# A change to a kernel

A Trainium2 kernel in raw Bass. Each change is traced through the code before it is run; then its result is given, and at the end why.

## The inputs

From the reference program:

~~~python
D_MODEL = 1024
BATCH = 1
SEQ = 256
DEPTH = 2
CHUNK = 64
QBLK = 128
N_ATTN_HEADS = 8
ATTN_HEAD_DIM = 64
N_IDX_HEADS = 8
IDX_HEAD_DIM = 64
TOPK_MAX = 256
N_GLA_HEADS = 4
GLA_HEAD_K = 64
GLA_HEAD_V = 128
GLA_GATE_RANK = 16
GLA_GATE_TAU = 16.0
D_FF = 2816
PLE_DIM = 256
EPS = 1e-6
ATTN_W = N_ATTN_HEADS * ATTN_HEAD_DIM
IDX_Q_W = N_IDX_HEADS * IDX_HEAD_DIM
GLA_K_W = N_GLA_HEADS * GLA_HEAD_K
GLA_V_W = N_GLA_HEADS * GLA_HEAD_V
SPLIT_SIZES = (ATTN_W, ATTN_W, ATTN_W, IDX_Q_W, IDX_HEAD_DIM, N_IDX_HEADS,
               GLA_K_W, GLA_K_W, GLA_V_W, GLA_V_W, GLA_GATE_RANK, D_MODEL, D_MODEL)
W_IN = 5720
kernel_name = "hybrid_dsa_gla_macaron_ple"
_drawn_inputs = setup_inputs
def setup_inputs(seed: int = 0) -> dict:
    key = jax.random.key(seed)
    ks = jax.random.split(key, 24)
    nrm = lambda k, shape, fan: jax.random.normal(k, shape, jnp.float32) * (fan ** -0.5)
    gain = lambda k, shape: 1.0 + 0.01 * jax.random.normal(k, shape, jnp.float32)
    L = DEPTH
    return {
        "x": jax.random.normal(ks[0], (BATCH, SEQ, D_MODEL), jnp.float32),
        "p": jax.random.normal(ks[1], (DEPTH, BATCH, SEQ, PLE_DIM), jnp.float32),
        "w_in": nrm(ks[2], (L, D_MODEL, W_IN), D_MODEL),
        "gla_gate_w2": nrm(ks[3], (L, GLA_GATE_RANK, GLA_K_W), GLA_GATE_RANK),
        "gla_gate_b": 0.1 * jax.random.normal(ks[4], (L, GLA_K_W), jnp.float32),
        "gla_norm": gain(ks[5], (L, GLA_HEAD_V)),
        "w_branch_a": nrm(ks[6], (L, ATTN_W, D_MODEL), ATTN_W),
        "w_branch_b": nrm(ks[7], (L, GLA_V_W, D_MODEL), GLA_V_W),
        "w_out": nrm(ks[8], (L, D_MODEL, D_MODEL), D_MODEL),
        "norm_ff1": gain(ks[9], (L, D_MODEL)),
        "norm_mix": gain(ks[10], (L, D_MODEL)),
        "norm_ff2": gain(ks[11], (L, D_MODEL)),
        "norm_ple": gain(ks[12], (L, D_MODEL)),
        "ff1_w_gate": nrm(ks[13], (L, D_MODEL, D_FF), D_MODEL),
        "ff1_w_up": nrm(ks[14], (L, D_MODEL, D_FF), D_MODEL),
        "ff1_w_down": nrm(ks[15], (L, D_FF, D_MODEL), D_FF),
        "ff2_w_gate": nrm(ks[16], (L, D_MODEL, D_FF), D_MODEL),
        "ff2_w_up": nrm(ks[17], (L, D_MODEL, D_FF), D_MODEL),
        "ff2_w_down": nrm(ks[18], (L, D_FF, D_MODEL), D_FF),
        "ple_w_proj": nrm(ks[19], (L, PLE_DIM, D_MODEL), PLE_DIM),
        "ple_w_gate": nrm(ks[20], (L, D_MODEL, D_MODEL), D_MODEL),
        "norm_final": gain(ks[21], (D_MODEL,)),
    }
def setup_inputs(seed=0):
    import zlib
    import numpy as np
    out = dict(_drawn_inputs(seed))
    spreads = {}
    factors = {'gla_gate_b': 3.043,
     'gla_norm': 8.0,
     'norm_ff1': 4.909,
     'norm_mix': 3.511,
     'norm_ff2': 8.0,
     'norm_ple': 8.0,
     'norm_final': 5.49}
    for name, (base, spread) in spreads.items():
        noise = np.random.default_rng([zlib.crc32(name.encode()), seed]).standard_normal(out[name].shape)
        drawn = base * np.exp(spread * noise) if base else spread * noise
        out[name] = __import__('jax').numpy.asarray(drawn.astype(out[name].dtype))
    for name, factor in factors.items():
        out[name] = (out[name] * factor).astype(out[name].dtype)
    return out
~~~

## The kernel

This version passes the check below. Parts that the changes do not touch are left out, as marked.

~~~python
from contextlib import ExitStack
import numpy as np
import concourse.bass as bass
from concourse import mybir
F32 = mybir.dt.float32
F32R = mybir.dt.float32r
ACT = mybir.ActivationFunctionType
ALU = mybir.AluOpType
AX_X = mybir.AxisListType.X
P = 128
EPS = 1e-6
N_FF = 11
FF1 = 0
MIX = 3 * N_FF
AV, SMALL, IQ, GQ, GK, AQ, AK, GV, GR = MIX, MIX + 2, MIX + 3, MIX + 5, MIX + 6, MIX + 7, MIX + 9, MIX + 11, MIX + 13
MGA, MGB, BRA, BRB, WOUT = MIX + 15, MIX + 19, MIX + 23, MIX + 25, MIX + 27
FF2 = WOUT + 4
PROJ = FF2 + 3 * N_FF
PGATE = PROJ + 1
CHUNKS = PGATE + 4
# ... lines 21 to 26 stand in the diff
LO_PLACE = 128
MOVING_PLACE = 192
BEFORE_HB = 96
TURNS = CHUNKS // SLOTS
assert CHUNKS % SLOTS == 0
# ... lines 32 to 43 left out
BANK_OF = {j: i % MIX_BANKS for i, j in enumerate(JOBS[:JOBS.index("mg0")])}
# ... lines 45 to 51 left out
FILLED_JOBS = [j for j in JOBS if not j.startswith(BY_CHUNK) and j not in ("ya1", "ya3", "yb1", "yb3")]
FILLS = [sum(1 for j in FILLED_JOBS if BANK_OF[j] == b) for b in range(MIX_BANKS)]
FILL_OF = {j: sum(1 for i in FILLED_JOBS[:n + 1] if BANK_OF[i] == BANK_OF[j]) for n, j in enumerate(FILLED_JOBS)}
STEPS = [(qt, r, m) for qt in range(2) for m in range(2) for r in range(2)]
# ... lines 56 to 62 stand in the diff
        def sb(name, shape, dt=F32):
            line = 16
            held = ctx.enter_context(nc.sbuf_tensor(name, [*shape[:-1], -(-shape[-1] // line) * line], dt))
            return held[(slice(None),) * (len(shape) - 1) + (slice(0, shape[-1]),)]
        def sem(name):
            return ctx.enter_context(nc.semaphore(name))
        psum = ctx.enter_context(nc.psum_tensor("psum", [P, 8, 512], F32))
        bank = [psum[:, b, :] for b in range(8)]
        sb("lead", [P, 96])
        x = sb("x", [P, 8, T])
        raw = sb("raw", [P, SLOTS, 2048])
        w_hi = sb("w_hi", [P, SLOTS, 2048], F32R)
        sb("before_w_lo", [P, LO_PLACE // 4])
        w_lo = sb("w_lo", [P, SLOTS, 2048], F32R)
        sb("before_hA", [P, (MOVING_PLACE - LO_PLACE) % 512 // 4])
        hA = [sb(f"hA_{part}", [P, 8, T], F32R) for part in ("hi", "lo")]
# ... lines 79 to 81 left out
        consts = sb("consts", [P, P + 6 * 64 + 512])
        silu = sb("silu", [P, 512])
        hidden = sb("hidden", [P, 2, 512])
        rb = sb("rb", [P, T])
        total = sb("total", [P, T])
        diag = sb("diag", [P, 2, P])
        ones = sb("ones", [P, P])
# ... lines 89 to 91 left out
        gate_sum, gate_act, up_sum, gated_up = (gates[:, 2 * i:2 * i + 2, :] for i in range(4))
# ... lines 93 to 98 left out
        squared = silu[:, :].rearrange("p (c t) -> p c t", t=T)
# ... lines 100 to 103 left out
        gains = sb("gains", [P, 5, 8])
# ... lines 105 to 120 left out
        with ExitStack() as over:
            over.enter_context(nc.sbuf_tensor("before_hB", [P, BEFORE_HB], F32))
            hB = [over.enter_context(nc.sbuf_tensor(f"hB_{part}", [P, 8, T], F32R)) for part in ("hi", "lo")]
            hid = [over.enter_context(nc.sbuf_tensor(f"hid_{part}", [P, 22, T], F32R)) for part in ("hi", "lo")]
        relu = sb("relu", [P, 2, 512])
# ... lines 126 to 141 left out
        qlev = sb("qlev", [P, 512])
        klev = sb("klev", [P, 512])
        qdec = sb("qdec", [P, 512])
        amat = sb("amat", [P, 2, 512])
# ... lines 146 to 151 stand in the diff
        reset = consts[:, P + 6 * 64:P + 6 * 64 + 512]
        def both(t):
            return t.unsqueeze(1).to_broadcast([P, 2, t.shape[-1]])
        def high(pair):
            return psum[:, pair:pair + 2, 0:T]
        landed = [sem(f"landed{s}") for s in range(SLOTS)]
        hi_ready = [sem(f"hi_ready{s}") for s in range(SLOTS)]
        lo_ready = [sem(f"lo_ready{s}") for s in range(SLOTS)]
        chunk_done = [sem(f"chunk_done{s}") for s in range(SLOTS)]
# ... lines 161 to 167 stand in the diff
        p_landed = sem("p_landed")
        w2_zeroed = sem("w2_zeroed")
        half_ready = sem("half_ready")
        ones_ready = sem("ones_ready")
        x_done = sem("x_done")
# ... lines 173 to 175 left out
        sq_added = sem("sq_added")
# ... lines 177 to 182 left out
        gate_scaled = sem("gate_scaled")
        silu_done = sem("silu_done")
        up_scaled = sem("up_scaled")
        hidden_done = sem("hidden_done")
        hidden_hi = sem("hidden_hi")
        hidden_lo = sem("hidden_lo")
        acc_ready = sem("acc_ready")
        p_hi = sem("p_hi")
# ... lines 191 to 196 stand in the diff
        tile_hi = sem("tile_hi")
        last_squares = sem("last_squares")
        final_scaled = sem("final_scaled")
        out_ready = sem("out_ready")
# ... lines 201 to 227 left out
        pe_ticks, dve_ticks, pool_ticks, sp_ticks = (sem(f"{e}_ticks") for e in ("pe", "dve", "pool", "sp"))
        START = 1
        def start_counts(eng, sems):
            for s in sems:
                eng.sem_inc(s, START)
        def wait_stands_alone(eng, ticks):
            eng.sem_inc(ticks, 1)
        def turn(L, n, g=0):
            return n % SLOTS, L * TURNS + n // SLOTS + g + 1
        def wait_drained(eng, L, job):
            eng.wait_ge(drained[BANK_OF[job]], L * PER_BANK[BANK_OF[job]] + INDEX_OF[job] + 1 + START)
        def wait_filled(eng, L, job):
            eng.wait_ge(filled[BANK_OF[job]], L * FILLS[BANK_OF[job]] + FILL_OF[job])
        def wait_free(eng, L, job):
            eng.wait_ge(drained[BANK_OF[job]], L * PER_BANK[BANK_OF[job]] + INDEX_OF[job] + START)
        def of_norm(L, k, pair):
            return (L * 4 + k) * 4 + pair
        def piece(i):
            return slice(512 * i, 512 * i + 512)
        block = ctx.enter_context(nc.Block())
        @block.sync
# ... lines 249 to 266 stand in the diff
                sp.dma_start(gnorm[:, :], a["gla_norm"][L].rearrange("(o n) -> o n", o=1).to_broadcast([P, P])
                             ).then_inc(layer_landed, 16)
                for n in range(SLOTS, CHUNKS if last else CHUNKS + SLOTS):
                    chunk(L, n)
                    if n == FF2 + 8:
                        sp.wait_ge(hidden_lo, L * 22 + 12)
                        wait_stands_alone(sp, sp_ticks)
                        sp.dma_start(p_in, a["p"][L]).then_inc(p_landed, 16)
            for i in range(4):
# ... lines 276 to 287 stand in the diff
                sp.wait_ge(out_ready, i + 1)
                sp.dma_start(out[:, 2 * i:2 * i + 2, :], final[:, 2 * i:2 * i + 2, :]).then_inc(stored, 16)
            sp.wait_ge(stored, 64)
        @block.tensor
        def _(pe):
            def operands(L, n, g=0):
                s, t = turn(L, n, g)
                pe.wait_ge(lo_ready[s], t + START)
                return s
# ... lines 297 to 300 left out
            def by_columns(s, o, h):
                wh, wl = (w[:, s, :].rearrange("p (k n) -> p k n", n=256) for w in (w_hi, w_lo))
                for c in range(2):
                    for k in range(8):
                        mm = three(o[:, c * T:(c + 1) * T], wh[:, k, c * P:(c + 1) * P], wl[:, k, c * P:(c + 1) * P],
                                   h[0][:, k, :], h[1][:, k, :], k == 0, k == 7)
                mm.then_inc(chunk_done[s], 1)
            def pairs(s, first, h, c, ks):
                wh, wl = (w[:, s, :].rearrange("p (k n) -> p k n", n=256) for w in (w_hi, w_lo))
                for k in ks:
                    mm = three(bank[first + c][:, 0:T], wh[:, k, c * P:(c + 1) * P], wl[:, k, c * P:(c + 1) * P],
                               h[0][:, k, :], h[1][:, k, :], k == 0, k == 7)
                return mm
            def by_pairs(s, first, h):
                pairs(s, first, h, 0, range(8))
                pairs(s, first, h, 1, range(8)).then_inc(chunk_done[s], 1)
            def by_tokens(s, o, h, ks, first, last, ahead=None):
# ... lines 318 to 324 left out
                return mm.then_inc(chunk_done[s], 1)
            def token_sums(L, k, b):
                pe.wait_ge(sq_added, of_norm(L, k, 4) + START)
                for t in range(2):
                    mm = pe.matmul(bank[b][:, T + t:T + t + 1], total[:, t * P:(t + 1) * P], ones[:, 0:1], start=True, stop=True)
                mm.then_inc(sums_done, 1)
            def spread(L, k, b):
                pe.wait_ge(diag_done, L * 4 + k + 1)
                pe.matmul(bank[b][:, 0:T], ones[:, :], diag[:, :, :].rearrange("p a t -> p (a t)"), start=True, stop=True
                          ).then_inc(rb_sum, 1)
            def ffn(L, off, f, h):
                F = L * 22 + f * 11
                k = 2 * f
                s = operands(L, off) if f else turn(L, off)[0]
                for m in range(4):
                    if f == 0 and m < 3:
                        pe.wait_ge(piece_lo, L * 3 + m + 1)
                    elif f == 0:
                        operands(L, off)
                    pe.wait_ge(h_ready, of_norm(L, k, m + 1))
# ... lines 345 to 362 stand in the diff
                    for u in range(8):
                        m, k = divmod(8 * c + u, 22)
                        if m == 0 and k == 0:
                            pe.wait_ge(hidden_lo, F + 10)
                            pe.wait_ge(rb_ready, L * 4 + 2 * f + 1)
                        if m == 0 and k == 20:
                            pe.wait_ge(hidden_lo, F + 11)
                        if m >= 2 and k == 0:
                            pe.wait_ge(x_done, L * 16 + 8 * f + m - 1)
                        for i in range(2):
                            mm = three(bank[DOWN_BANKS[m] + i][:, 0:T], wh[:, u, i * P:(i + 1) * P], wl[:, u, i * P:(i + 1) * P],
# ... lines 374 to 376 left out
                    mm.then_inc(chunk_done[s], 1)
            def mix(L):
# ... lines 379 to 399 left out
                def tiles_ready(k):
                    if k % 2 == 0:
                        pe.wait_ge(h_ready, of_norm(L, 1, k // 2 + 1))
                av = lambda t: bank[BANK_OF[f"av{t}"]]
                by_tokens(operands(L, AV), av, hA, range(0, 4), True, False, tiles_ready)
                token_sums(L, 1, 6)
                by_tokens(operands(L, AV + 1), av, hA, range(4, 8), False, True, tiles_ready)
                spread(L, 1, 6)
                chunk(SMALL, "small")
                chunk(IQ, "iq0")
# ... lines 410 to 416 stand in the diff
                for j in range(0, 8, 2):
                    if j < 4:
                        wait_drained(pe, L, f"iq{j // 2}")
# ... lines 420 to 422 left out
                pe.wait_ge(layer_landed, (L + 1) * 64)
                wait_free(pe, L, "glog")
                for c in range(2):
                    mm = pe.matmul(bank[BANK_OF["glog"]][:, c * T:(c + 1) * T], w2[:, c * P:(c + 1) * P], ikT[0:24, 1, :],
# ... lines 427 to 519 left out
                def gla_out(t):
# ... lines 521 to 529 left out
                    for pair in range(2):
                        for c in chunks:
                            at = (2 * pair + t) * P + 64 * (c % 2)
# ... lines 533 to 578 left out
                for i in range(4):
# ... lines 580 to 584 left out
                    if i == 0:
# ... lines 586 to 589 left out
                        mm.then_inc(chunk_done[s], 1)
                        continue
                    if i == 3:
                        pe.wait_ge(x_done, L * 16 + 5)
                    by_pairs(s, first, hB)
            def embed(L):
                s = operands(L, PROJ)
                pe.wait_ge(p_lo, L + 1)
                wh, wl = (w[:, s, :].rearrange("p (k n) -> p k n", n=1024) for w in (w_hi, w_lo))
                for m in range(8):
                    for k in range(2):
                        mm = three(bank[m // 2][:, (m % 2) * T:(m % 2 + 1) * T], wh[:, k, m * P:(m + 1) * P], wl[:, k, m * P:(m + 1) * P],
                                   pT_hi_[:, k, :], pT_lo_[:, k, :], k == 0, k == 1)
                mm.then_inc(chunk_done[s], 1)
                token_sums(L, 3, 7)
                for i in range(4):
                    s = operands(L, PGATE + i)
                    if i == 0:
# ... lines 608 to 631 stand in the diff
        def _(act):
            steps = [0]
            def step(L, ins):
                ins.then_inc(scalar_step, 1)
                steps[0] += 1
                act.wait_ge(scalar_step, L * SCALAR_STEPS + steps[0])
            def split(L, n, g=0):
                s, t = turn(L, n, g)
                act.wait_ge(landed[s], t * 16)
                act.wait_ge(chunk_done[s], t - 1 + START)
                act.activation(w_hi[:, s, :], raw[:, s, :], ACT.Copy).then_inc(hi_ready[s], 1)
            def chunk_products(L, n, g=0):
                s, t = turn(L, n, g)
                act.wait_ge(chunk_done[s], t + START)
            def take_pair(L, k, m, h):
                if k:
                    act.wait_ge(x_done, L * 16 + 4 * (k - 1) + m + 1)
                if k == 1 and m == 0:
                    act.wait_ge(layer_landed, (L + 1) * 64)
                for c in (2 * m, 2 * m + 1):
                    dst = final[:, c, :] if h is None else h[0][:, c, :]
                    ins = act.activation(dst, x[:, c, :], ACT.Copy, scale=gains[:, k, c:c + 1])
                ins.then_inc(h_hi_ready, 1)
                act.wait_ge(sq_added, of_norm(L, k, m) + START)
                act.activation(squared[:, :, :], x[:, 2 * m:2 * m + 2, :], ACT.Square).then_inc(sq_done, 1)
            def split_pieces(L, n):
                s, t = turn(L, n)
                act.wait_ge(landed[s], t * 16)
                act.wait_ge(chunk_done[s], t - 1 + START)
                for i in range(4):
                    act.activation(w_hi[:, s, piece(i)], raw[:, s, piece(i)], ACT.Copy).then_inc(piece_hi if i < 3 else hi_ready[s], 1)
            def take_rb(L, k, b):
                act.wait_ge(rb_sum, L * 4 + k + 1)
                act.activation(rb[:, :], bank[b][:, 0:T], ACT.Copy).then_inc(rb_ready, 1)
            def ffn(L, off, f, k, h):
                F = L * 22 + f * 11
# ... lines 668 to 689 left out
            def mix(L):
# ... lines 691 to 742 left out
                def exps(j):
# ... lines 744 to 747 left out
                    for i in range(2):
                        ins = act.activation(prob[:, j % 2, i * nk:(i + 1) * nk], relu[:, j % 2, i * nk:(i + 1) * nk], ACT.Exp,
# ... lines 750 to 788 left out
                for q in range(4):
# ... lines 790 to 793 left out
                    for pair in range(2):
                        h = 2 * pair + hh
                        ins = act.activation(go[:, t, h * P:(h + 1) * P], bank[BANK_OF[f"go{q}"]][:, pair * P:(pair + 1) * P],
                                             ACT.Square, accum_out=gss[:, 4 * t + h:4 * t + h + 1])
                    ins.then_inc(gss_done, 1)
                for t in range(2):
                    wait_filled(act, L, f"gT{t}")
                    act.activation(obT_hi[:, :, t * P:(t + 1) * P], bank[BANK_OF[f"gT{t}"]][:, :].rearrange("p (h t) -> p h t", h=4),
                                   ACT.Copy).then_inc(gT_hi_ready, 1)
# ... lines 803 to 805 left out
                for i in range(4):
                    act.wait_ge(merged, L * 4 + i + 1)
                    act.activation(hB[0][:, 2 * i:2 * i + 2, :], gate_b[:, 2 * i:2 * i + 2, :], ACT.Copy).then_inc(merged_hi, 1)
# ... lines 809 to 815 left out
            def embed(L, last):
                split(L, PROJ + 3)
                take_rb(L, 3, 7)
                for i in range(3):
                    n = PGATE + i
                    act.wait_ge(pgate_scaled, L * 4 + i + 1)
                    act.activation(gate_act, gate_sum, ACT.Tanh, scale=0.5).then_inc(pgate_tanh, 1)
                    if n + 3 == CHUNKS and not last:
                        split_pieces(L, n + 3)
                    elif n + 3 < CHUNKS or not last:
                        split(L, n + 3)
                    take_pair(L, 4, i, None if last else hB)
# ... lines 828 to 848 stand in the diff
                mix(L)
                ffn(L, FF2, 1, 3, hA)
                embed(L, last)
                assert steps[0] == SCALAR_STEPS, steps
                steps[0] = 0
            act.wait_ge(half_ready, 1)
            act.activation(rsum[:, 0, :], half_neg[:, 0:2], ACT.Copy)
            act.wait_ge(gain_landed, 16)
            def first_squares(m):
                act.wait_ge(sq_added, of_norm(0, 0, m) + START)
                act.activation(squared[:, :, :], x[:, 2 * m:2 * m + 2, :], ACT.Square).then_inc(sq_done, 1)
            for m in range(4):
                act.wait_ge(x_landed[m], 16)
                for c in (2 * m, 2 * m + 1):
                    ins = act.activation(hB[0][:, c, :], x[:, c, :], ACT.Copy, scale=gains[:, 0, c:c + 1])
                ins.then_inc(h_hi_ready, 1)
                act.wait_ge(piece_landed[m] if m < 3 else landed[0], 16)
# ... lines 866 to 875 stand in the diff
        def _(pool):
            steps = [0]
            def step(L, ins):
                ins.then_inc(pool_step, 1)
                steps[0] += 1
                pool.wait_ge(pool_step, L * POOL_STEPS + steps[0])
            def root(L, out_, done):
                pool.tensor_tensor(out_, out_, half_neg[:, 0:out_.shape[1]], ALU.pow).then_inc(done, 1)
            def norm(L, k, pairs=4):
                for m in range(pairs):
                    pool.wait_ge(sq_done, of_norm(L, k, m + 1))
                    if m == 0:
                        pool.tensor_tensor(total[:, :], squared[:, 0, :], squared[:, 1, :], ALU.add).then_inc(sq_added, 1)
                    else:
                        pool.wait_ge(sq_added, of_norm(L, k, m) + START)
                        step(L, pool.tensor_tensor(total[:, :], total[:, :], squared[:, 0, :], ALU.add))
                        pool.tensor_tensor(total[:, :], total[:, :], squared[:, 1, :], ALU.add).then_inc(sq_added, 1)
# ... lines 893 to 896 left out
            pool.memset(ones[:, :], 1.0).then_inc(ones_ready, 1)
# ... lines 898 to 901 left out
            def layer(L, last):
# ... lines 903 to 905 left out
                pool.tensor_tensor(klev[:, :], gkT[:, :], lev[:, :], ALU.mult).then_inc(lev_ready, 1)
                pool.tensor_tensor(qdec[:, :], gqT[:, :], qdec[:, :], ALU.mult).then_inc(lev_ready, 1)
                for j in range(7):
                    if j < 6:
# ... lines 910 to 912 left out
                        pool.tensor_tensor(qlev[:, :], gqT[:, :], lev[:, :], ALU.mult).then_inc(lev_ready, 1)
                    if j:
                        for hh in range(2):
# ... lines 916 to 918 left out
                            at = amat[:, hh, :].rearrange("p (n w) -> p n w", w=1 << j)[:, :, 1 << j - 1:1 << j]
                            pool.tensor_tensor(at, at, masked[:, hh, 0:256].rearrange("p (n w) -> p n w", w=1 << j - 1), ALU.add
                                               ).then_inc(masked_added, 1)
                for t in range(2):
# ... lines 923 to 925 left out
                    step(L, pool.tensor_scalar(gr, gss[:, 4 * t:4 * t + 4], 1.0 / P, EPS, ALU.mult, ALU.add))
                    root(L, gr, grstd_done)
                norm(L, 2)
                norm(L, 3)
# ... lines 930 to 936 stand in the diff
        def _(dve):
            steps = [0]
            def step(L, ins):
                ins.then_inc(vector_step, 1)
                steps[0] += 1
                dve.wait_ge(vector_step, L * VECTOR_STEPS + steps[0])
            def split(L, n, g=0):
                s, t = turn(L, n, g)
                dve.wait_ge(hi_ready[s], t)
                dve.tensor_tensor(w_lo[:, s, :], raw[:, s, :], w_hi[:, s, :].bitcast(F32), ALU.subtract).then_inc(lo_ready[s], 1)
            def chunk_products(L, n, g=0):
                s, t = turn(L, n, g)
                dve.wait_ge(chunk_done[s], t + START)
            def split_pieces(L, n):
                s, t = turn(L, n)
                for i in range(4):
                    if i < 3:
                        dve.wait_ge(piece_hi, (L + 1) * 3 + i + 1)
                    else:
                        dve.wait_ge(hi_ready[s], t)
                    dve.tensor_tensor(w_lo[:, s, piece(i)], raw[:, s, piece(i)], w_hi[:, s, piece(i)].bitcast(F32), ALU.subtract
                                      ).then_inc(piece_lo if i < 3 else lo_ready[s], 1)
            def rest_pair(L, k, m, h):
                dve.wait_ge(h_hi_ready, of_norm(L, k, m + 1))
                for c in (2 * m, 2 * m + 1):
                    ins = dve.scalar_tensor_tensor(out=h[1][:, c, :], in0=x[:, c, :], scalar=gains[:, k, c:c + 1],
                                                   in1=h[0][:, c, :].bitcast(F32), op0=ALU.mult, op1=ALU.subtract)
                ins.then_inc(h_ready, 1)
            def add_half(L, m, first):
                xs = x[:, 2 * m:2 * m + 2, :]
                dve.scalar_tensor_tensor(out=xs, in0=high(first), scalar=0.5, in1=xs, op0=ALU.mult, op1=ALU.add
                                         ).then_inc(x_done, 1)
            def mean_square(L, k, b):
                dve.wait_ge(sums_done, L * 4 + k + 1)
                dve.tensor_scalar(mean[:, :], bank[b][:, T:T + 2], 1.0 / D, EPS, ALU.mult, ALU.add).then_inc(mean_done, 1)
# ... lines 972 to 977 stand in the diff
                    n = off + 2 * g
                    if g == 0:
# ... lines 980 to 990 stand in the diff
                    split(L, n + 4)
                    dve.wait_ge(hidden_hi, F + g + 1)
                    dve.tensor_tensor(hid[1][:, 2 * g:2 * g + 2, :], gated_up, hid[0][:, 2 * g:2 * g + 2, :].bitcast(F32),
                                      ALU.subtract).then_inc(hidden_lo, 1)
                for c in range(N_FF):
                    n = off + DOWN + c
# ... lines 997 to 1007 left out
                    if f == 1 and c == 0:
                        dve.wait_ge(p_hi, L + 1)
                        dve.tensor_tensor(small_lo[:, 2, :], p_in, small_hi[:, 2, :].bitcast(F32), ALU.subtract).then_inc(p_lo, 1)
            def tiles(b):
                return bank[b].rearrange("p (c t) -> p c t", t=T)
            def two_tiles(job):
                return tiles(BANK_OF[job])
            def take(L, job, dst):
                dve.tensor_tensor(dst, two_tiles(job), both(rb), ALU.mult).then_inc(drained[BANK_OF[job]], 1)
            def top_k(L, qt, halfway=None):
                nk = P * (qt + 1)
                sc = score[:, qt, 0:nk]
                step(L, dve.memset(score[0:64, qt, nk - 64:nk], INADMISSIBLE))
                for eight in range(8):
                    if eight == 4 and halfway is not None:
                        halfway()
                    wait_stands_alone(dve, dve_ticks)
                    step(L, dve.max(top8[:, :], sc))
                    wait_stands_alone(dve, dve_ticks)
# ... lines 1027 to 1033 stand in the diff
                    dve.tensor_scalar(r[:, :], rstd[:, :], factor, None, ALU.mult)
                split(L, MIX + 4)
                dve.wait_ge(rb_ready, L * 4 + 2)
                chunk_products(L, SMALL)
# ... lines 1038 to 1042 left out
                for j in range(8):
# ... lines 1044 to 1046 left out
                    for i in range(2):
# ... lines 1048 to 1050 left out
                        if j % 4 == 0 and i == 0:
                            ins = dve.tensor_scalar(sc, rl, wi[:, qt, h:h + 1], None, ALU.mult)
                        else:
                            ins = dve.scalar_tensor_tensor(out=sc, in0=rl, scalar=wi[:, qt, h:h + 1], in1=sc,
# ... lines 1055 to 1057 left out
                        else:
                            ins.then_inc(scores_added, 1)
# ... lines 1060 to 1062 left out
                dve.scalar_tensor_tensor(out=gqT[:, :].rearrange("p (c t) -> p c t", t=T), in0=two_tiles(name), scalar=0.125, in1=both(rb),
                                         op0=ALU.mult, op1=ALU.mult).then_inc(drained[BANK_OF[name]], 1)
# ... lines 1065 to 1072 left out
                dve.tensor_tensor_scan(bcum[:, :], reset, dist[:, :], 0.0, ALU.mult, ALU.add).then_inc(gla_scan, 1)
# ... lines 1074 to 1106 left out
                def normalise(j):
# ... lines 1108 to 1110 left out
                    for i in range(2):
                        pr = prob[:, j % 2, i * nk:(i + 1) * nk]
                        ins = dve.tensor_scalar(pr, pr, rsum[:, j % 2, i:i + 1], None, ALU.mult)
# ... lines 1114 to 1134 left out
                for c, u, job in [(1, u1, "U1"), (2, u0[:, 1, :, :], "U0")]:
                    for pair in range(2):
                        ins = dve.scalar_tensor_tensor(out=state[:, c, pair, :], in0=state[:, c - 1, pair, :],
# ... lines 1138 to 1141 left out
                def rest_oa(n):
                    qt, _, m = STEPS[2 * n]
                    dve.wait_ge(oa_hi_ready, L * 4 + n + 1)
                    at = (slice(0, P), slice(2 * m, 2 * m + 2), slice(qt * P, (qt + 1) * P))
# ... lines 1146 to 1183 left out
                for t in range(2):
                    dve.wait_ge(grstd_done, L * 2 + t + 1)
                    for hh in range(2):
                        name = f"go{2 * t + hh}"
                        for pair in range(2):
                            h = 2 * pair + hh
                            ins = dve.scalar_tensor_tensor(out=go[:, t, h * P:(h + 1) * P],
# ... lines 1191 to 1218 left out
                for i in range(4):
# ... lines 1220 to 1222 left out
                    dve.tensor_tensor(flat_(gb), flat_(ga), flat_(gb), ALU.add).then_inc(merged, 1)
                    if i == 1:
                        split(L, WOUT + 1)
                    if i % 2:
                        for u in (i - 1, i):
                            dve.wait_ge(merged_hi, L * 4 + u + 1)
                            dve.tensor_tensor(hB[1][:, 2 * u:2 * u + 2, :], gate_b[:, 2 * u:2 * u + 2, :],
                                              hB[0][:, 2 * u:2 * u + 2, :].bitcast(F32), ALU.subtract).then_inc(merged_lo, 1)
# ... lines 1231 to 1239 left out
            def embed(L, last):
                split(L, PROJ + 3)
                dve.wait_ge(rb_ready, L * 4 + 4)
                for i in range(3):
                    n = PGATE + i
                    chunk_products(L, n)
                    dve.tensor_tensor(gate_sum, tiles(4 + i), both(rb), ALU.mult).then_inc(pgate_scaled, 1)
                    if i and not last:
                        rest_pair(L, 4, i - 1, hB)
                    dve.wait_ge(pgate_tanh, L * 4 + i + 1)
                    step(L, dve.scalar_tensor_tensor(out=gate_act, in0=gate_act, scalar=1.0, in1=tiles(i), op0=ALU.add, op1=ALU.mult))
                    xs = x[:, 2 * i:2 * i + 2, :]
                    dve.scalar_tensor_tensor(out=xs, in0=gate_act, scalar=0.5, in1=xs, op0=ALU.mult, op1=ALU.add).then_inc(x_done, 1)
                    if n + 3 == CHUNKS and not last:
# ... lines 1254 to 1271 stand in the diff
                if not last:
                    for c in range(2):
                        dve.wait_ge(h_hi_ready if c else tile_hi, of_norm(L, 4, 4) if c else (L + 1))
                        ins = dve.scalar_tensor_tensor(out=hB[1][:, 6 + c, :], in0=x[:, 6 + c, :], scalar=gains[:, 4, 6 + c:7 + c],
                                                       in1=hB[0][:, 6 + c, :].bitcast(F32), op0=ALU.mult, op1=ALU.subtract)
                    ins.then_inc(h_ready, 1)
                mean_square(L, 4, 4)
                if not last:
                    split(L, PGATE + 6)
            start_counts(dve, lo_ready)
            def layer(L, last):
                ffn(L, FF1, 0, 1, hA)
                mix(L)
                ffn(L, FF2, 1, 3, hA)
                embed(L, last)
                assert steps[0] == VECTOR_STEPS, steps
                steps[0] = 0
            dve.wait_ge(gain_landed, 16)
            for m in range(4):
                dve.wait_ge(x_landed[m], 16)
                rest_pair(0, 0, m, hB)
                if m < 3:
                    dve.wait_ge(piece_hi, m + 1)
                else:
# ... lines 1296 to 1306 stand in the diff
            dve.wait_ge(h_hi_ready, of_norm(L_N, 0, 3))
            dve.wait_ge(final_scaled, 2)
            for i in range(4):
                dve.tensor_tensor(final[:, 2 * i:2 * i + 2, :], final[:, 2 * i:2 * i + 2, :], both(bank[4][:, 0:T]), ALU.mult
# ... lines 1311 to 1369 left out
~~~

## The check

Each version is built for the chip and then run in the instruction-level simulator with its race detector on. The run must end, and the outputs must be finite and agree with the reference within bounds. A version can fail by a data race, a semaphore race, a deadlock, NaN or inf, wrong values, a read of memory that it has not written, or a refusal by the build. The simulator fills memory that was never written with NaN and refuses most reads of bytes that still belong to an earlier tile. The race detector takes semaphore waits and drains, with what follows from them, as order. Queue order serves between TensorE's matmuls and transposes, except in the row-tile case below; on another engine it does not order a compute instruction's write after an earlier compute instruction's read, whatever the distance. It also counts as data races, when nothing orders them, two engines on one PSUM bank and 32-partition quadrant, reads included; two matmuls from different row tiles of one tiling mode into one bank and quadrant; and two Pool instructions in which different Q7 cores both read or both write the same 16 partitions, the cores being counted from each operand's start partition. A wait on an engine's compute instruction covers its earlier compute instructions. Most reads of SBUF or PSUM bytes last written under another tensor's name are refused, padding included.

## Change 1, to the kernel above

~~~diff
--- before.py
+++ after.py
@@ -21,6 +21,8 @@
 DOWN = 2 * N_FF
 WOUT_BANKS = (6, 0, 2, 6)
 DOWN_BANKS = (4, 6, 4, 6)
+LAST_TILES = (5, 7)
+UP_BANKS = (6, 7, 0, 1, 2, 3)
 SLOTS = 3
 T = 256
 D = 1024
@@ -56,7 +58,7 @@
 REPLACED = -3.3e38
 INADMISSIBLE = -2.9e38
 FAR = -1e30
-VECTOR_STEPS, SCALAR_STEPS, POOL_STEPS = 64, 8, 14
+VECTOR_STEPS, SCALAR_STEPS, POOL_STEPS = 65, 8, 14
 def hybrid_trunk(nc, a, out):
     L_N = a["gla_gate_w2"].shape[0]
     with ExitStack() as ctx:
@@ -146,6 +148,7 @@
         state = sb("state", [P, 3, 2, P])
         p_in = relu[:, 0, :]
         final = gates[:, 8:16, :]
+        last_squared = relu[:, 1, :].rearrange("p (c t) -> p c t", t=T)
         lev = ikT[:, :, :].rearrange("p a t -> p (a t)")
         go = iqT[:, :, :].rearrange("p a t -> p (a t)").rearrange("p (a t) -> p a t", a=2)
         ident = consts[:, 0:P]
@@ -161,7 +164,10 @@
         piece_landed = [sem(f"piece_landed{i}") for i in range(3)]
         piece_hi = sem("piece_hi")
         piece_lo = sem("piece_lo")
+        next_hi = sem("next_hi")
+        next_lo = sem("next_lo")
         const_landed = sem("const_landed")
+        masks_landed = sem("masks_landed")
         gain_landed = sem("gain_landed")
         x_landed = [sem(f"x_landed{i}") for i in range(4)]
         layer_landed = sem("layer_landed")
@@ -191,6 +197,7 @@
         p_lo = sem("p_lo")
         pgate_scaled = sem("pgate_scaled")
         pgate_tanh = sem("pgate_tanh")
+        tile_ready = sem("tile_ready")
         tile_scaled = sem("tile_scaled")
         tile_tanh = sem("tile_tanh")
         tile_added = sem("tile_added")
@@ -249,18 +256,16 @@
         def _(sp):
             def chunk(L, n):
                 s, t = turn(L, n)
-                if not (isinstance(L, int) and L == 0 and n < SLOTS):
+                if L or n >= SLOTS:
                     sp.wait_ge(lo_ready[s], t - 1 + START)
                     wait_stands_alone(sp, sp_ticks)
                 at = L * CHUNKS + n
-                src = a["weights"][at] if isinstance(at, int) else a["weights"][bass.ds(at, 1)].rearrange("o p n -> p (o n)")
-                sp.dma_start(raw[:, s, :], src).then_inc(landed[s], 16)
+                sp.dma_start(raw[:, s, :], a["weights"][at]).then_inc(landed[s], 16)
             def layer(L, last):
                 sp.wait_ge(h_ready, of_norm(L, 0, 4))
                 sp.wait_ge(w2_zeroed, 1)
                 wait_stands_alone(sp, sp_ticks)
-                sp.dma_start(gains[:, 1:5, :], a["gains"][L, :, 1:5, :] if isinstance(L, int) else
-                             a["gains"][bass.ds(L, 1), :, 1:5, :].rearrange("o p k m -> p (o k) m")).then_inc(layer_landed, 16)
+                sp.dma_start(gains[:, 1:5, :], a["gains"][L, :, 1:5, :]).then_inc(layer_landed, 16)
                 sp.dma_start(w2[GA_ROW:GA_ROW + 16, :], a["gla_gate_w2"][L]).then_inc(layer_landed, 16)
                 sp.dma_start(gbias[:, :], a["gla_gate_b"][L].rearrange("(c p) -> p c", p=P),
                              allow_slow_non_contiguous=True).then_inc(layer_landed, 16)
@@ -276,12 +281,11 @@
                 sp.dma_start(x[:, 2 * i:2 * i + 2, :], a["x"][:, 2 * i:2 * i + 2, :]).then_inc(x_landed[i], 16)
                 if i == 0:
                     sp.dma_start(gains[:, 0, :], a["gains"][0, :, 0, :]).then_inc(gain_landed, 16)
-                sp.dma_start(raw[:, 0, piece(i)], a["weights"][0, :, piece(i)]).then_inc(piece_landed[i] if i < 3 else landed[0], 16)
-            sp.dma_start(ident, a["consts"][:, 0:P]).then_inc(const_landed, 16)
             chunk(0, 1)
             chunk(0, 2)
-            sp.dma_start(consts[:, P:], a["consts"][:, P:]).then_inc(const_landed, 16)
-            with sp.Fori(0, L_N - 1) as L:
+            sp.dma_start(ident, a["consts"][:, 0:P]).then_inc(const_landed, 16)
+            sp.dma_start(consts[:, P:], a["consts"][:, P:]).then_inc(masks_landed, 16)
+            for L in range(L_N - 1):
                 layer(L, False)
             layer(L_N - 1, True)
             for i in range(4):
@@ -345,18 +349,29 @@
                     for c in range(2):
                         mm = pairs(s, 0, h, c, (2 * m, 2 * m + 1))
                 mm.then_inc(chunk_done[s], 1)
-                token_sums(L, k, 4)
-                s = operands(L, off + 1)
-                pairs(s, 2, h, 0, range(8))
-                spread(L, k, 4)
-                pairs(s, 2, h, 1, range(8)).then_inc(chunk_done[s], 1)
-                for g in range(1, N_FF):
-                    s = operands(L, off + 2 * g)
-                    pe.wait_ge(gate_scaled, F + g)
-                    by_pairs(s, 0, h)
-                    s = operands(L, off + 2 * g + 1)
-                    pe.wait_ge(up_scaled, F + g)
-                    by_pairs(s, 2, h)
+                s = turn(L, off + 1)[0] if L == 0 and f == 0 else operands(L, off + 1)
+                for m in range(4):
+                    if m == 2:
+                        token_sums(L, k, 4)
+                    if L == 0 and f == 0:
+                        if m < 3:
+                            pe.wait_ge(next_lo, m + 1)
+                        else:
+                            operands(L, off + 1)
+                    for c in range(2):
+                        mm = pairs(s, 2, h, c, (2 * m, 2 * m + 1))
+                mm.then_inc(chunk_done[s], 1)
+                for q in range(2, 2 * N_FF):
+                    s = operands(L, off + q)
+                    if q in (4, 5):
+                        pe.wait_ge(gate_scaled, F + 1)
+                    elif q in (6, 7):
+                        pe.wait_ge(up_scaled, F + 1)
+                    elif q >= 8:
+                        pe.wait_ge(up_scaled if q % 2 else gate_scaled, F + q // 2 - 2)
+                    if q == 2:
+                        spread(L, k, 4)
+                    by_columns(s, bank[UP_BANKS[(q - 2) % 6]], h)
                 for c in range(N_FF):
                     s = operands(L, off + DOWN + c)
                     wh, wl = (w[:, s, :].rearrange("p (u n) -> p u n", n=256) for w in (w_hi, w_lo))
@@ -410,7 +425,7 @@
                 chunk(IQ + 1, "iq1")
                 wait_drained(pe, L, "small")
                 wait_free(pe, L, "wi")
-                pe.wait_ge(const_landed, 32)
+                pe.wait_ge(const_landed, 16)
                 for t in range(2):
                     mm = pe.transpose(bank[BANK_OF["wi"]][:, t * P:(t + 1) * P], ikT[:, 1, t * P:(t + 1) * P], ident)
                 done(mm, "wi")
@@ -608,24 +623,29 @@
                         pe.wait_ge(h_ready, of_norm(L, 3, 4))
                     if i == 3:
                         pe.wait_ge(rb_ready, L * 4 + 4)
-                    by_columns(s, bank[4 + i], hA)
+                    if i < 3:
+                        by_columns(s, bank[4 + i], hA)
+                    else:
+                        pe.wait_ge(pgate_scaled, L * 4 + 2)
+                        pairs(s, LAST_TILES[0], hA, 0, range(8)).then_inc(tile_ready, 1)
+                        pairs(s, LAST_TILES[1] - 1, hA, 1, range(8)).then_inc(chunk_done[s], 1)
                     if i == 0:
                         spread(L, 3, 7)
             start_counts(pe, chunk_done)
             pe.wait_ge(ones_ready, 1)
-            with pe.Fori(0, L_N) as L:
+            for L in range(L_N):
                 ffn(L, FF1, 0, hB)
                 mix(L)
                 ffn(L, FF2, 1, hA)
                 embed(L)
             pe.wait_ge(sq_added, of_norm(L_N, 0, 3) + START)
-            for t in range(2):
-                half = slice(t * P, (t + 1) * P)
-                pe.matmul(bank[4][:, T + t:T + t + 1], total[:, half], ones[:, 0:1], start=True, stop=False)
-                for c in range(2):
-                    if t == 0:
-                        pe.wait_ge(last_squares, c + 1)
-                    mm = pe.matmul(bank[4][:, T + t:T + t + 1], squared[:, c, half], ones[:, 0:1], start=False, stop=c == 1)
+            for c in range(3):
+                if c:
+                    pe.wait_ge(last_squares, c)
+                for t in range(2):
+                    half = slice(t * P, (t + 1) * P)
+                    mm = pe.matmul(bank[4][:, T + t:T + t + 1], last_squared[:, c - 1, half] if c else total[:, half], ones[:, 0:1],
+                                   start=c == 0 and t == 0, stop=c == 2, skip_group_check=True)
             mm.then_inc(sums_done, 1)
             spread(L_N, 0, 4)
         @block.scalar
@@ -828,21 +848,19 @@
                 for c in range(2):
                     act.wait_ge(pgate_scaled if c else tile_scaled, (L * 4 + 4) if c else (L + 1))
                     act.activation(gate_act[:, c, :], gate_sum[:, c, :], ACT.Tanh, scale=0.5).then_inc(pgate_tanh if c else tile_tanh, 1)
-                if last:
-                    act.wait_ge(sq_added, of_norm(L, 4, 3) + START)
-                    for c in range(2):
-                        act.wait_ge(x_done if c else tile_added, (L * 16 + 16) if c else (L + 1))
-                        act.activation(squared[:, c, :], x[:, 6 + c, :], ACT.Square).then_inc(last_squares, 1)
-                    for c in range(2):
+                    act.wait_ge(x_done if c else tile_added, (L * 16 + 16) if c else (L + 1))
+                    if last:
+                        act.activation(last_squared[:, c, :], x[:, 6 + c, :], ACT.Square).then_inc(last_squares, 1)
                         act.activation(final[:, 6 + c, :], x[:, 6 + c, :], ACT.Copy, scale=gains[:, 4, 6 + c:7 + c]).then_inc(final_scaled, 1)
-                else:
-                    for c in range(2):
-                        act.wait_ge(x_done if c else tile_added, (L * 16 + 16) if c else (L + 1))
+                    else:
                         act.activation(hB[0][:, 6 + c, :], x[:, 6 + c, :], ACT.Copy, scale=gains[:, 4, 6 + c:7 + c]
                                        ).then_inc(h_hi_ready if c else tile_hi, 1)
+                if not last:
                     act.wait_ge(sq_added, of_norm(L, 4, 3) + START)
                     act.activation(squared[:, :, :], x[:, 6:8, :], ACT.Square).then_inc(sq_done, 1)
                     split(L, PGATE + 6)
+            for i in range(4):
+                act.dma_start(raw[:, 0, piece(i)], a["weights"][0, :, piece(i)]).then_inc(piece_landed[i] if i < 3 else landed[0], 16)
             start_counts(act, drained)
             def layer(L, last):
                 ffn(L, FF1, 0, 1, hA)
@@ -866,10 +884,13 @@
                 act.activation(w_hi[:, 0, piece(m)], raw[:, 0, piece(m)], ACT.Copy).then_inc(piece_hi if m < 3 else hi_ready[0], 1)
                 if m:
                     first_squares(m - 1)
-            first_squares(3)
-            split(0, 1)
+            act.wait_ge(landed[1], 16)
+            for i in range(4):
+                act.activation(w_hi[:, 1, piece(i)], raw[:, 1, piece(i)], ACT.Copy).then_inc(next_hi if i < 3 else hi_ready[1], 1)
+                if i == 0:
+                    first_squares(3)
             split(0, 2)
-            with act.Fori(0, L_N - 1) as L:
+            for L in range(L_N - 1):
                 layer(L, False)
             layer(L_N - 1, True)
         @block.gpsimd
@@ -930,7 +951,7 @@
                 norm(L, 4, 3 if last else 4)
                 assert steps[0] == POOL_STEPS + before - last, steps
                 steps[0] = before
-            with pool.Fori(0, L_N - 1) as L:
+            for L in range(L_N - 1):
                 layer(L, False)
             layer(L_N - 1, True)
         @block.vector
@@ -972,6 +993,8 @@
                 dve.wait_ge(rstd_done, L * 4 + k + 1)
                 dve.tensor_tensor(diag[:, :, :], both(ident), rstd[:, :].unsqueeze(2).to_broadcast([P, 2, P]), ALU.mult
                                   ).then_inc(diag_done, 1)
+            def products(q):
+                return high(2 * q) if q < 2 else tiles(UP_BANKS[(q - 2) % 6])
             def ffn(L, off, f, k, h):
                 F = L * 22 + f * 11
                 for g in range(N_FF):
@@ -980,11 +1003,11 @@
                         split(L, n + 3)
                         dve.wait_ge(rb_ready, L * 4 + 2 * f + 1)
                     chunk_products(L, n)
-                    dve.tensor_tensor(gate_sum, high(0), both(rb), ALU.mult).then_inc(gate_scaled, 1)
+                    dve.tensor_tensor(gate_sum, products(2 * g), both(rb), ALU.mult).then_inc(gate_scaled, 1)
                     if g:
                         split(L, n + 3)
                     chunk_products(L, n + 1)
-                    dve.tensor_tensor(up_sum, high(2), both(rb), ALU.mult).then_inc(up_scaled, 1)
+                    dve.tensor_tensor(up_sum, products(2 * g + 1), both(rb), ALU.mult).then_inc(up_scaled, 1)
                     dve.wait_ge(up_scaled, F + g + 1)
                     dve.wait_ge(silu_done, F + g + 1)
                     dve.tensor_tensor(gated_up, up_sum, gate_act, ALU.mult).then_inc(hidden_done, 1)
@@ -1027,7 +1050,7 @@
                     step(L, dve.match_replace(sc, top8[:, :], sc, REPLACED))
                 dve.tensor_scalar(selbias[:, qt, 0:nk], sc, -3.0e38, FAR, ALU.is_ge, ALU.mult).then_inc(selected, 1)
             def mix(L):
-                dve.wait_ge(const_landed, 32)
+                dve.wait_ge(masks_landed, 16)
                 split(L, MIX + 3)
                 dve.wait_ge(rstd_done, L * 4 + 2)
                 for r, factor in ((r_eighth, 0.125), (r_less, -0.125), (r_half, 0.5)):
@@ -1254,18 +1277,18 @@
                         split_pieces(L, n + 3)
                     elif n + 3 < CHUNKS or not last:
                         split(L, n + 3)
-                chunk_products(L, PGATE + 3)
                 for c in range(2):
-                    dve.tensor_tensor(gate_sum[:, c, :], tiles(7)[:, c, :], rb[:, :], ALU.mult).then_inc(pgate_scaled if c else tile_scaled, 1)
-                if not last:
-                    rest_pair(L, 4, 2, hB)
-                for c in range(2):
+                    if c:
+                        chunk_products(L, PGATE + 3)
+                    else:
+                        dve.wait_ge(tile_ready, L + 1)
+                    dve.tensor_tensor(gate_sum[:, c, :], bank[LAST_TILES[c]][:, 0:T], rb[:, :], ALU.mult
+                                      ).then_inc(pgate_scaled if c else tile_scaled, 1)
+                    if c == 0 and not last:
+                        rest_pair(L, 4, 2, hB)
                     dve.wait_ge(pgate_tanh if c else tile_tanh, (L * 4 + 4) if c else (L + 1))
                     g = gate_act[:, c, :]
-                    ins = dve.scalar_tensor_tensor(out=g, in0=g, scalar=1.0, in1=tiles(3)[:, c, :], op0=ALU.add, op1=ALU.mult)
-                    if c:
-                        step(L, ins)
-                for c in range(2):
+                    step(L, dve.scalar_tensor_tensor(out=g, in0=g, scalar=1.0, in1=tiles(3)[:, c, :], op0=ALU.add, op1=ALU.mult))
                     xs = x[:, 6 + c, :]
                     dve.scalar_tensor_tensor(out=xs, in0=gate_act[:, c, :], scalar=0.5, in1=xs, op0=ALU.mult, op1=ALU.add
                                              ).then_inc(x_done if c else tile_added, 1)
@@ -1296,11 +1319,17 @@
                     dve.wait_ge(hi_ready[0], 1)
                 dve.tensor_tensor(w_lo[:, 0, piece(m)], raw[:, 0, piece(m)], w_hi[:, 0, piece(m)].bitcast(F32), ALU.subtract
                                   ).then_inc(piece_lo if m < 3 else lo_ready[0], 1)
-            split(0, 1)
+            for i in range(4):
+                if i < 3:
+                    dve.wait_ge(next_hi, i + 1)
+                else:
+                    dve.wait_ge(hi_ready[1], 1)
+                dve.tensor_tensor(w_lo[:, 1, piece(i)], raw[:, 1, piece(i)], w_hi[:, 1, piece(i)].bitcast(F32), ALU.subtract
+                                  ).then_inc(next_lo if i < 3 else lo_ready[1], 1)
+            split(0, 2)
             dve.wait_ge(const_landed, 16)
             mean_square(0, 0, 4)
-            split(0, 2)
-            with dve.Fori(0, L_N - 1) as L:
+            for L in range(L_N - 1):
                 layer(L, False)
             layer(L_N - 1, True)
             dve.wait_ge(rb_sum, L_N * 4 + 1)
~~~

### Trace

1. The hunks in order.
 - Constants: `LAST_TILES = (5, 7)`, `UP_BANKS = (6, 7, 0, 1, 2, 3)`, `VECTOR_STEPS` 64 to 65.
 - `last_squared` views `relu[:, 1, :]`. New semaphores: `next_hi`, `next_lo`, `masks_landed`, `tile_ready`.
 - Sync: layer loops are unrolled. The four loads of `raw[:, 0, piece(i)]` move to the scalar queue. `const_landed` now counts one DMA and `masks_landed` the other.
 - TensorE `ffn`: chunk `off + 1` runs by pairs of k. Chunks q = 2..21 write whole banks from `UP_BANKS`, and the waits change.
 - TensorE `mix`: the wait falls to 16. `embed`: tile 3 goes to banks 5 and 6 with `tile_ready`. The final sums become one group in bank 4.
 - Scalar: the last pair is interleaved, DMAs are issued, slot 1 is split in pieces.
 - Vector: `products`, per-tile tail of `embed`, split of slot 1 in pieces, `split(0, 2)` before `mean_square`.

2. The last tiles of `embed`. TensorE executes `pairs(s, LAST_TILES[0], hA, 0, range(8))`; `pairs` writes `bank[first + c]`, so bank 5 + 0 = 5. The second call is `pairs(s, LAST_TILES[1] - 1, hA, 1, ...)`, with first = 6 and c = 1, so bank 7. Step 1's "banks 5 and 6" is wrong: they are 5 and 7. The reader uses `bank[LAST_TILES[c]][:, 0:T]`, banks 5 and 7, so the addresses agree.

3. Who used bank 5 and bank 7 before? Bank 5 held gate tile i = 1, read by Vector as `tiles(4 + i)` with `pgate_scaled`. The new wait is `pgate_scaled >= L*4 + 2`. Increments per layer are 3 from the i loop and 1 from c = 1, so 4; L*4 + 2 means i = 0 and 1 drained. Bank 7 held `token_sums(L, 3, 7)` and `spread(L, 3, 7)`; `pe.wait_ge(rb_ready, L * 4 + 4)` covers the scalar read, and Vector's mean read precedes `diag_done`, on which spread waited. Closed.

4. Does Vector on bank 5 meet TensorE on another bank only? `tile_ready` rises on completion of bank 5's last matmul, once per layer, target L + 1. TensorE then writes bank 7 while Vector reads 5 and, via `tiles(3)`, bank 3. Bank 3 was written by PROJ earlier. Different banks, so no collision. Closed by `dve.wait_ge(tile_ready, L + 1)`.

5. Can the tail deadlock? Vector c = 0: scale, `tile_scaled`; `rest_pair(L, 4, 2)` waits `h_hi_ready` for pair 2, which scalar's `take_pair(L, 4, 2)` gives before the tail. Vector waits `tile_tanh`, forms x tile 6, increments `tile_added`. Scalar c = 0: tanh, then waits `tile_added`, then writes `hB[0][:, 6]`. Vector c = 1 waits chunk PGATE+3, scales, `pgate_scaled`; scalar c = 1 tanh; Vector adds, `x_done`. No cycle. The step count: one `step` formerly for c = 1, now for both, so 64 + 1 = 65. The old c = 0 instruction had no step of its own and its read relied on the later one; now each has its wait. `gate_act[:, c]` is separate by c.

6. `last_squared` is `relu[:, 1, :]`, which shares its tensor with `p_in` at index 0 only. Scalar writes it in the last layer; TensorE reads it after `last_squares`. Earlier readers of `relu[:, 1]` are in `mix`, long ordered through the chain to x. The name of the tensor is `relu`, so the name rule holds. The old code waited `sq_added` only because `squared` was in use; that reason is gone. `final` is `gates[:, 8:16]`, and `gate_sum` etc. are indices 0..7, so it is disjoint. Operands: `squared` and `last_squared` are both F32.

7. Final sums group. Order: (c=0,t=0) start=True, column T; (c=0,t=1) start=False, column T+1; then c = 1 and 2 for both columns. The Trainium skill's page on PSUM says a first matmul clears the bits of the whole bank on its quadrants, so column T+1 has clear bits and the second matmul overwrites. Later ones accumulate. `last_squared[:, c - 1, half]` at c = 1, 2 gives tiles 0, 1, with `last_squares` waits 1 and 2. `mm` is (2, 1). Values are correct. Bank 4's old readers: gate tile 0, `pgate_scaled` well past. TensorE reached tile 3 only after `pgate_scaled >= L*4 + 2`. Closed.

8. `ffn` up banks. q = 2..21 maps to (q-2)%6: q=2→6, 3→7, 4→0, 5→1, 6→2, 7→3, 8→6, 9→7, and q=21→19%6=1→7. Gate g = 0 sits in banks 0,1 and up 0 in 2,3. Waits: q=4,5 write banks 0,1, after `gate_scaled >= F+1`. q=6,7 write 2,3 after `up_scaled >= F+1`. q=8 rewrites bank 6 of q=2 (gate of g=1): F + 8//2 - 2 = F+2, correct. q=9: `up_scaled` F+2, bank 7 of q=3, g=1. q=20: F+8, replacing q=14, g=7, the eighth gate. Correct.

9. Who held banks 6 and 7 when q = 2 and 3 write? For f = 0 at L > 0: bank 7 held the previous layer's tile c = 1, read by Vector before `x_done` 16. TensorE's m = 3 wait `h_ready` of norm(L,0,4) follows Vector's last `h_ready` increment of that tail, after the read. Bank 6 held tile i = 2, read earlier. For f = 1, WOUT banks 6 and 0,2,6 pass via x; `h_ready` needs `x_done` of every pair. Banks 4 and 6 by `token_sums` and DOWN: bank 4 is outside `UP_BANKS`.

10. DOWN_BANKS = (4, 6, 4, 6), so m = 0 writes banks 4, 5 and m = 1 writes 6, 7. q=20 and 21 sit in 6 and 7 as gate and up of g = 10. Is m = 1 guarded? m = 0, k = 20 waits `hidden_lo >= F + 11`, which Vector issues after scaling g = 10 and TensorE reaches before m = 1. Bank 4 at m = 0 was read by scalar's `take_rb`; `rb_ready` is awaited. Bank 5 is idle. Then banks 0..3, last q = 16..19, were scaled earlier.

11. Does one column group per bank survive `by_columns`? Within bank 6, c = 0 starts and ends before c = 1 starts, and c = 1's start clears bits only. Vector's `products` uses `tiles(b)`, shape [P, 2, T], fitting `both(rb)`. For q < 2 `high(0)` and `high(2)` match the pairs.

12. TensorE `spread(L, k, 4)` now sits at q = 2 after `operands`. Is a cycle possible? `operands(L, off + 2)` needs Vector `split` of off+2. In a later layer, the previous layer's tail splits PGATE+6, i.e. off+2, after `mean_square(L, 4, 4)`, which needs `token_sums`, issued at m = 2 of chunk off+1, and Pool's `rstd_done`. `token_sums` needs `sq_added` of 4, which needs scalar's square before its `split(L, PGATE + 6)`. chunk off+1 needs slot 1, split earlier. For f = 1, the left-out `mix` tail carries the splits; `operands` for off+1 then off+2. Where `mean_square(…,1…)` stands relative to the off+2 split in that tail is in lines not shown; the printed layers give no cycle.

13. First layer: Vector does `split(0, 2)` before `mean_square(0,0,4)`, and scalar `split(0, 2)` needs `landed[2]` only. `next_lo` reaches 3 and `lo_ready[1]` its 1 + START. `mean_square(0, 0, 4)` reads bank 4 after `sums_done`; TensorE writes only 2,3 then 6. The first layer's `ident` wait of 16 stays, used by `diag`.

14. Constants: `const_landed` is one DMA of 16; `mix` on Vector waits `masks_landed >= 16`. TensorE's `ident` needs the first only. Are `consts` masks read by Pool without a wait? Any mask use by Pool would lie in lines left out, but Vector's `mix` wait precedes its mask use. Other waits on 32 do not appear in the printed lines.

15. Scalar DMAs into raw slot 0 are issued first on the scalar queue. `landed[0]` gets 16 from piece 3, as before, each piece its own semaphore. Slot 0's reload in the loop waits `lo_ready[0]`. Sync's `if L or n >= SLOTS` skips waits only at L = 0, n < 3. At L > 0, layer starts at n = SLOTS, so the preload runs through n = CHUNKS+2 of the previous layer.

16. Unrolled semaphores: targets are absolute in L, unchanged. `gr`-style steps reset by `steps[0] = 0` and the `before` lines. Step counts use L times 65: vector targets agree if all layers take the same steps, asserted.

17. Ranking: no certain fault. The riskiest new access is TensorE's write to banks 6 and 7 at q = 2, 3 over the previous stage's products, closed by `pe.wait_ge(h_ready, of_norm(L, k, m + 1))`. The remaining risk lies in left-out splits around the second `ffn`. The forecast is a pass.

Verdict before the run: it passes the check (chance of passing: 77 in 100).

### Result

The version passed the check. It also gave the right result on a Trainium2 chip.

## Why change 1 passed

A near version failed with a semaphore race:

~~~text
SemaphoreRace: DVE (I-13018) waits for semaphore $119 const_landed >= 16, which can be met by SP (I-59) (incremented it to 16) and also by SP (I-60) (incremented it to 32): on hardware the wait may pass after either.
~~~

From that version to this one:

~~~diff
--- before.py
+++ after.py
@@ -168,4 +168,5 @@
         next_lo = sem("next_lo")
         const_landed = sem("const_landed")
+        masks_landed = sem("masks_landed")
         gain_landed = sem("gain_landed")
         x_landed = [sem(f"x_landed{i}") for i in range(4)]
@@ -284,5 +285,5 @@
             chunk(0, 2)
             sp.dma_start(ident, a["consts"][:, 0:P]).then_inc(const_landed, 16)
-            sp.dma_start(consts[:, P:], a["consts"][:, P:]).then_inc(const_landed, 16)
+            sp.dma_start(consts[:, P:], a["consts"][:, P:]).then_inc(masks_landed, 16)
             for L in range(L_N - 1):
                 layer(L, False)
@@ -425,5 +426,5 @@
                 wait_drained(pe, L, "small")
                 wait_free(pe, L, "wi")
-                pe.wait_ge(const_landed, 32)
+                pe.wait_ge(const_landed, 16)
                 for t in range(2):
                     mm = pe.transpose(bank[BANK_OF["wi"]][:, t * P:(t + 1) * P], ikT[:, 1, t * P:(t + 1) * P], ident)
@@ -1050,5 +1051,5 @@
                 dve.tensor_scalar(selbias[:, qt, 0:nk], sc, -3.0e38, FAR, ALU.is_ge, ALU.mult).then_inc(selected, 1)
             def mix(L):
-                dve.wait_ge(const_landed, 32)
+                dve.wait_ge(masks_landed, 16)
                 split(L, MIX + 3)
                 dve.wait_ge(rstd_done, L * 4 + 2)
~~~

The easiest place to break was the constants. Two sync DMAs are now issued back to back, `ident` and then `consts[:, P:]`, and Vector reaches `dve.wait_ge(const_landed, 16)` only after `split(0, 2)`. In the near version both DMAs incremented `const_landed`. The message names Vector's wait and the two SP increments, to 16 and to 32, either of which could meet it.

The deciding rule comes from the message: a wait must not be satisfiable by an increment that is ordered neither after the wait nor after the increments that the wait counts. The Trainium skill's page on DMA adds the chip side: two DMAs in flight on one semaphore can fill the count before the first has landed. Here that could let `diag` read an unfinished `ident`.

The passing version sends the masks to `masks_landed`. `const_landed` then has one producer. TensorE's transpose needs only `ident`, so 16 suffices, and Vector's `mix` waits `masks_landed` at 16.

The earlier kernel also had two increments and a wait for 16. There sync issued `ident` before the two weight chunks, and Vector's `split(0, 1)`, which stands behind `landed[1]`, came before the wait.

The reused banks are held by waits: bank 5 by `pe.wait_ge(pgate_scaled, L * 4 + 2)`, and `UP_BANKS` by waits such as `F + q // 2 - 2`, which is F+2 at q = 8.

The trace in hindsight. The forecast was right. Steps 3, 8, 9 and 10 decided it, closing bank reuse. Step 14 recorded that `const_landed` is one DMA of 16 but never asked what two DMAs on one semaphore would do; that was the near version's fault.

Step 1 said "tile 3 goes to banks 5 and 6"; it is 5 and 7, as step 2 corrected. Step 13 said "TensorE writes only 2,3 then 6"; `spread(L, k, 4)` also writes bank 4 at q = 2, behind `diag_done`. The same step said that scalar's `split(0, 2)` needs `landed[2]` only; it also waits for `chunk_done[2]` at START, which TensorE's `start_counts` gives. Step 12 wrote `mean_square(…,1…)` for the second `ffn`; its norm is k = 2, from `k = 2 * f`.

Steps 12 and 14 rested partly on left-out lines: the splits before the second `ffn` and any mask use by Pool. The pass shows no fault there in the simulator, and the separate chip run gave the right result.

To carry over. When DMA issues are moved together or a wait is moved later, list every increment of each DMA semaphore and check that each increment that a wait for a partial total does not count is ordered after that wait or after the increments that it counts.
